# A change to a kernel

A Trainium2 kernel in Tile. Each change is traced through the code before it is run; then its result is given, and at the end why.

## The inputs

From the reference program:

~~~python
D_MODEL = 1024
BATCH = 1
SEQ = 256
DEPTH = 2
GRID_W = 64
CTX_LEN = 256
D_MIX = D_MODEL
N_HEADS_MLA = 8
QK_NOPE_DIM = 64
QK_ROPE_DIM = 32
QK_HEAD_DIM = QK_NOPE_DIM + QK_ROPE_DIM
V_HEAD_DIM = 64
Q_LORA_RANK = 384
KV_LORA_RANK = 256
D_ATTN = N_HEADS_MLA * V_HEAD_DIM
D_CONV = D_MIX // 4
CONV_WIDTH = 31
D_POOL = D_MIX // 4
POOL_WINDOWS = (2, 4, 8, 16)
POOL_GROUP_DIM = D_POOL // len(POOL_WINDOWS)
ROPE_THETA = 10000.0
Q_BLOCK = 128
OFF_Q = 0
OFF_KV = OFF_Q + Q_LORA_RANK
OFF_KR = OFF_KV + KV_LORA_RANK
OFF_CONV = OFF_KR + QK_ROPE_DIM
OFF_POOL = OFF_CONV + 2 * D_CONV
D_IN = OFF_POOL + D_POOL
N_GROUPS = 4
EXPERTS_PER_GROUP = 8
N_EXPERTS = N_GROUPS * EXPERTS_PER_GROUP
TOP_K_IN_GROUP = 2
D_EXPERT = D_MODEL // 4
LN_EPS = 1e-5
RMS_EPS = 1e-6
DEEPNORM_ALPHA = (2 * DEPTH) ** 0.25
DEEPNORM_BETA = (8 * DEPTH) ** -0.25
kernel_name = "hymba_mla_conformer_pool_hmoe_diffusion_trunk"
~~~

## The kernel

This version passes the check below. Parts that the changes do not touch are left out, as marked.

~~~python
import math
from contextlib import ExitStack
import concourse.bass as bass
import concourse.tile as tile
from concourse import mybir
from concourse.bass import ds
from concourse._compat import with_exitstack
FT = mybir.dt.float32
FR = mybir.dt.float32r
BF = mybir.dt.bfloat16
I32 = mybir.dt.int32
AF = mybir.ActivationFunctionType
OP = mybir.AluOpType
AX = mybir.AxisListType
D = 1024
L = 2
E = 32
NG, EG = 4, 8
H = 8
DE = 256
LN_EPS, RMS_EPS = 1e-5, 1e-6
ALPHA = (2 * L) ** 0.25
QSCALE = 1.0 / math.sqrt(96.0)
CAP = 64
RING = 6
FILL = ((0, 1, 1, 1, 1, 3), (4, 0, 0, 0))
PA = (0, 1)
VP = (5, 7, 9)
SPG = ((2, 4, 6, 10, 12, 14, 16, 18, 20), (2, 4, 6, 10, 12, 14, 16, 20))
SHARE = (0, 1)
@with_exitstack
def trunk(ctx: ExitStack, tc: tile.TileContext, a, out, dbg=None, cap=CAP):
    nc = tc.nc
    V, S, G, T = nc.vector, nc.scalar, nc.gpsimd, nc.tensor
    MP = bass.MemoryType.PSUM
    def dump(name, ap):
        if dbg is not None and name in dbg:
            nc.gpsimd.dma_start(dbg[name], ap)
    per = ctx.enter_context(tc.tile_pool(name="per", bufs=1))
    dr = ctx.enter_context(tc.tile_pool(name="dr", bufs=1, space=bass.MemoryType.DRAM))
    plan = []
    def ada_src(l, sec):
        w = a["w_ada"][l, :, sec * D:(sec + 1) * D].rearrange("(p j) c -> p j c", j=8)
        for jp in range(4):
            plan.append((("ada", l, sec, jp), w[:, 2 * jp:2 * jp + 2, :], (2, D)))
    def in_src(l):
        w = a["w_in"][l].rearrange("(p j) c -> p j c", j=8)
        for n, c0 in (("a", 672), ("g", 928), ("p", 1184)):
            plan.append(((n, l), w[:, :, c0:c0 + 256], (8, 256)))
    def inq_src(l):
        w = a["w_in"][l].rearrange("(p j) c -> p j c", j=8)
        for h in range(2):
            plan.append((("q", l, h), w[:, 4 * h:4 * h + 4, 0:384], (4, 384)))
    def ink_src(l):
        w = a["w_in"][l].rearrange("(p j) c -> p j c", j=8)
        for h in range(2):
            plan.append((("k", l, h), w[:, 4 * h:4 * h + 4, 384:672], (4, 288)))
    def uq_src(l):
        w = a["uq"][l].rearrange("(p j) c -> p j c", j=3)
        for h in range(2):
            plan.append((("uq", l, h), w[:, :, 512 * h:512 * h + 512], (3, 512)))
    def ukv_src(l):
        plan.append((("ukv", l), a["w_ukv"][l].rearrange("(p j) c -> p j c", j=2), (2, 1024)))
    def out_src(l):
        w = a["w_out"][l].rearrange("(b p) c -> p b c", p=128)
        for hf in range(2):
            for bb in (1, 0):
                plan.append((("out", l, hf, bb), w[:, 4 * bb:4 * bb + 4, 512 * hf:512 * hf + 512], (4, 512)))
    def expert(nm, l, pick):
        if nm == "wd":
            return [pick(a["w_down"][l]).rearrange("o (p j) c -> p (o j) c", j=2)]
        h = int(nm[1])
        return [pick(a[w][l]).rearrange("o (p j) c -> p (o j) c", j=8)[:, 4 * h:4 * h + 4, :]
                for w in ("w_gate", "w_up")]
    def exp_src(l):
        def piece(nm, key, pick):
            plan.append(((nm,) + key, lambda: expert(nm, l, pick), (2, 1024)))
        def pair(nm, i):
            for e in (2 * i, 2 * i + 1):
                piece(nm, (l, e), lambda w, e=e: w[e:e + 1])
        def picked(nm):
            piece(nm, ("v",), lambda w: w[ds(extra[0], 1)])
# ... lines 83 to 102 left out
        for key in ((0, 3), (0, 4), (0, 5)) if l == 0 else ((1, 4),):
# ... lines 104 to 111 left out
    issued, done_n, live = [0], [0], {}
    free, retired, extra = [], [], []
    def slot(t):
        free.append(t)
        pump()
    def pump():
        while issued[0] < len(plan) and free:
# ... lines 119 to 133 left out
            issued[0] += 1
    def get(key):
        return live[key][0]
    def done(key):
        assert plan[done_n[0]][0] == key, (key, plan[done_n[0]][0])
        t = live.pop(key)[1]
        done_n[0] += 1
        if not any(t is r for r in retired):
            free.append(t)
        pump()
    cpk = per.tile([128, 17], FT, name="cpk")
# ... lines 145 to 147 left out
    x = per.tile([128, 4, D], FT, name="x")
    cr = per.tile([128, 2178], FT, name="cr")
    cst = cr[:, 0:1154]
    rw = cr[:, 1154:2178].rearrange("p (k c) -> p k c", k=4)
    def first_loads():
        for t in range(4):
            nc.sync.dma_start(x[:, t, :], a["x" if t < 2 else "ctx"][0, 128 * (t % 2):128 * (t % 2) + 128, :])
    for k in range(RING):
        slot(per.tile([128, 2048], FT, name=f"ring{k}"))
# ... lines 157 to 160 left out
    def small(l):
        nc.scalar.dma_start(rw, a["rpack"][l])
        pk = per.tile([128, 655], FT, tag="ppack", name="ppack")
        nc.scalar.dma_start(pk, a["ppack"][l])
        P = {"gq": pk[:, 0:3], "gkv": pk[:, 3:5], "prm": pk[:, 5:75].rearrange("p (b k) -> p b k", b=2),
             "plw": pk[:, 75:331].rearrange("p (b c) -> p b c", b=2),
             "wr": pk[:, 331:619].rearrange("p (j c) -> p j c", j=8), "brb": pk[:, 619:655], "rows": rw}
        return P
    iot = per.tile([128, 512], FT, name="iot")
    G.iota(iot, pattern=[[1, 512]], base=1, channel_multiplier=0, allow_small_or_imprecise_dtypes=True)
    tokid = per.tile([128, 4], FT, name="tokid")
    G.iota(tokid, pattern=[[128, 4]], base=1, channel_multiplier=1, allow_small_or_imprecise_dtypes=True)
    ident = per.tile([128, 128], FT, name="ident")
    V.tensor_scalar(ident, iot[:, :128], tokid[:, 0:1], None, op0=OP.is_equal)
    upper = per.tile([128, 128], BF, name="upper")
    V.tensor_scalar(upper, iot[:, :128], tokid[:, 0:1], None, op0=OP.is_gt)
    ones = per.tile([128, 128], BF, name="ones")
    V.memset(ones, 1.0)
    scw = per.tile([128, 8, 38], FT, name="scw")
    V.memset(scw, 0.0)
    sg = per.tile([128, 2, 8], FT, name="sg")
# ... lines 182 to 185 left out
    d4 = per.tile([128, 4], FT, name="d4")
    G.iota(d4, pattern=[[-1, 4]], base=4, channel_multiplier=0, allow_small_or_imprecise_dtypes=True)
    d8 = per.tile([128, 8], FT, name="d8")
    G.iota(d8, pattern=[[-1, 8]], base=8, channel_multiplier=0, allow_small_or_imprecise_dtypes=True)
    caps = per.tile([128, 7], FT, name="caps")
    G.iota(caps, pattern=[[cap, 7]], base=cap, channel_multiplier=0, allow_small_or_imprecise_dtypes=True)
    nhalf = per.tile([128, 8], FT, name="nhalf")
    V.memset(nhalf, -0.5)
    def rsqrt(dst, src, n):
        G.tensor_tensor(dst, src, nhalf[:, :n], op=OP.pow)
    def big(tag, shape, dt, name):
        return per.tile(shape, dt, tag=tag, name=name)
    def blocks(tag, n, m, dt, name):
        na = (2048 if tag[0] == "c" else 3072) // m
        out_ = []
        for part, k in (("a", min(n, na)), ("b", n - na)):
            if k > 0:
                t = big(tag + part, [128, k, m], dt, name + part)
                out_ += [t[:, i, :] for i in range(k)]
        return out_
    PLACE = {1: (0, 0), 4: (0, 1), 2: (0, 2), 5: (0, 3), 0: (1, 0), 3: (1, 1)}
# ... lines 207 to 209 left out
    def ada_mm(l, sec, ps, j0, j1):
        k = PLACE[sec][1]
        for jq in range(j0, j1):
            w = get(("ada", l, sec, jq))
            for jj in range(2):
                j = 2 * jq + jj
                for q in range(4):
                    T.matmul(ps[32 * q:32 * q + 32, :256], scw[:, j, 6 - 2 * k:38 - 2 * k],
                             w[:, jj, q * 256:q * 256 + 256], start=(j == 0), stop=(j == 7),
                             skip_group_check=True, tile_position=(0, 32 * q))
            done(("ada", l, sec, jq))
    def ada_add(l, sec, ps):
        kind = PLACE[sec][0]
        if (l, kind) not in raw:
            raw[l, kind] = per.tile([128, 256], FT, name=f"raw{l}{kind}")
            V.tensor_copy(raw[l, kind], ps[:, :256])
        else:
            V.tensor_tensor(raw[l, kind], raw[l, kind], ps[:, :256], op=OP.add)
    def ada(l, sec, psum):
        ps = psum()
        ada_mm(l, sec, ps, 0, 4)
        ada_add(l, sec, ps)
    def ada_scales(l, rows, e):
        A = per.tile([128, 256], FT, tag="Arow", name="Arow", bufs=1)
        e.tensor_tensor(A, raw[l, 0], rows[:, 0, :], op=OP.add)
        e.tensor_scalar(A, A, onecol, None, op0=OP.add)
        e.tensor_tensor(A, A, rows[:, 2, :], op=OP.mult)
        return A
    def ada_rows(l, rows):
        A = per.tile([128, 256], FT, tag="Arow", name="Arow", bufs=1)
        B = per.tile([128, 256], FT, tag="Brow", name="Brow", bufs=1)
        V.scalar_tensor_tensor(A, raw[l, 0], onecol, rows[:, 0, :], op0=OP.add, op1=OP.add)
        V.tensor_tensor(B, A, rows[:, 3, :], op=OP.mult)
        V.tensor_tensor(B, B, raw[l, 1], op=OP.add)
        V.tensor_tensor(B, B, rows[:, 1, :], op=OP.add)
        V.tensor_tensor(A, A, rows[:, 2, :], op=OP.mult)
        return A, B
    def ada_channels(A, B):
        out_ = []
        for src in (A, B):
            t = per.tile([128, 8, 32], FT, tag="chan", name="chan", bufs=2)
            V.transpose(t, src.rearrange("p (pl j) -> p j pl", j=8))
            out_.append(t)
        return out_
    def row_to_all(dst, src, r, q0, nq):
        v = src.rearrange("(q r) c -> r q c", r=32)[r:r + 1, q0:q0 + nq]
        nc.sync.dma_start(dst.rearrange("p (q c) -> p q c", q=nq), v.to_broadcast([128, nq, 256]))
    def stats_chain(st, mv, rstd, nmr):
        V.bn_aggr(mv, st)
        V.tensor_scalar(rstd, mv[:, 1:2], LN_EPS, None, op0=OP.add)
        rsqrt(rstd, rstd, 1)
        V.scalar_tensor_tensor(nmr, mv[:, 0:1], -1.0, rstd, op0=OP.mult, op1=OP.mult)
    def mixing(l, P, norm):
        nq = 4 if l == 0 else 2
        NQ = 128 * nq
        ns = nq // 2
        with ExitStack() as cs:
            sb = cs.enter_context(tc.tile_pool(name=f"A{l}", bufs=1, reuse_waits="tile"))
            pp = cs.enter_context(tc.tile_pool(name=f"PA{l}", bufs=8, space=MP, reuse_waits="tile"))
            def psum():
                return pp.tile([128, 512], FT, tag="p", name="p")
            def t2(dt, n=512):
                return sb.tile([128, n], dt, tag="t2", name="t2", bufs=11)
            def wtile(dt):
                return sb.tile([128, 1024], dt, tag="w", name="w", bufs=4)
            lo_n = [0]
            def wsplit(src, n, eng=None):
                hv, lv = (wtile(FR)[:, :n].rearrange("p (a b) -> p a b", a=src.shape[1]) for _ in range(2))
                h_, l_ = (v if len(src.shape) == 3 else v.rearrange("p a (b c) -> p a b c", b=src.shape[2])
                          for v in (hv, lv))
                S.activation(h_, src, AF.Copy)
                lo_n[0] += 1
                (eng or (G if lo_n[0] in SPG[l] else V)).tensor_tensor(l_, src, h_.bitcast(FT), op=OP.subtract)
                return hv, lv
            def mm3(ps, lh, ll, rh, rl, start, stop):
                T.matmul(ps, lh, rh, start=start, stop=False, skip_group_check=True)
                T.matmul(ps, lh, rl, start=False, stop=False, skip_group_check=True)
                T.matmul(ps, ll, rh, start=False, stop=stop, skip_group_check=True)
# ... lines 288 to 302 left out
            hw = per.tile([128, 2, 33], FT, name="hw", tag="hw")
            V.tensor_scalar(hw[:, :, 0:31], prm[:, :, 0:31], 0.5, None, op0=OP.mult)
            V.tensor_scalar(hw[:, :, 31:33], prm[:, :, 32:34], 0.5, None, op0=OP.mult)
            A_, B_ = ada_rows(l, rows)
# ... lines 307 to 335 left out
            def proj_block(src, c):
                wh, wl = wsplit(src[:, :, c * 128:(c + 1) * 128], 1024)
                ps = psum()
                for j in range(8):
                    T.matmul(ps[:, :NQ], wh[:, j, :], hTh[j][:, :NQ], start=(j == 0), stop=False)
                    T.matmul(ps[:, :NQ], wh[:, j, :], hTl[j][:, :NQ], start=False, stop=False)
                    T.matmul(ps[:, :NQ], wl[:, j, :], hTh[j][:, :NQ], start=False, stop=(j == 7))
                return ps
# ... lines 344 to 361 left out
            def conv_taps(b, k0, k1):
                acc = accs[b][:, :NQ].rearrange("p (s c) -> p s c", c=256)
                for k in range(k0, k1):
                    uk = us[b][:, k:k + 542].rearrange("p (s c) -> p s c", c=271)[:, :ns, :256]
                    if k == 0:
                        V.tensor_scalar(acc, uk, hw[:, b, 0:1], prm[:, b, 31:32], op0=OP.mult, op1=OP.add)
                    else:
                        V.scalar_tensor_tensor(acc, uk, hw[:, b, k:k + 1], acc, op0=OP.mult, op1=OP.add)
            pus = [pu_[:, b, :544] for b in range(2)]
            W = 544 if l == 0 else 272
# ... lines 372 to 422 left out
            def rms_T(pss, width, nj, g, dst=None):
                nb = len(pss)
                ss = sb.tile([128, 4], FT, tag="ss", name="ss", bufs=2)
# ... lines 426 to 450 left out
            kr = sb.tile([128, 4, 32], FT, tag="kr", name="kr")
# ... lines 452 to 478 left out
            kt2 = sb.tile([128, 4, 512], FT, tag="kt2", name="kt2")
            KT = [cv1[1][:, 512 * k:512 + 512 * k] for k in range(4)] + [kt2[:, k, :] for k in range(4)]
            QT = [cv0[k][:, o + NQ * e:o + NQ * e + NQ] for k, o in ((1, 0), (0, 1024), (0, 0), (1, 1024))
# ... lines 482 to 495 left out
            def k_pair(hp):
                ps = psum()
                cols = slice(128 * hp, 128 * hp + 128)
                for j in range(2):
                    for n, (x1, x2) in enumerate(((wkh, kT[j][0]), (wkh, kT[j][1]), (wkl, kT[j][0]))):
                        T.matmul(ps, x1[:, j, cols], x2, start=(j == 0 and n == 0), stop=(j == 1 and n == 2))
                S.activation(KT[2 * hp][0:64, :], ps[0:64, :], AF.Copy)
                V.tensor_copy(KT[2 * hp + 1][64:128, :], ps[64:128, :])
            def q_pair(hp):
# ... lines 505 to 516 left out
                if hp % 2:
                    done(("uq", l, hp // 2))
            for hp in range(4):
                k_pair(hp)
# ... lines 521 to 528 left out
            cst = sb.tile([128, 4, 6], FT, tag="cst", name="cst")
            cmv = sb.tile([128, 4, 2], FT, tag="cmv", name="cmv")
            crs = sb.tile([128, 4], FT, tag="crs", name="crs")
            cps = []
            for t in range(nq):
# ... lines 534 to 537 left out
                V.bn_aggr(cmv[:, t, :], cst[:, t, :])
                cps.append(ps)
            V.tensor_scalar(crs[:, :nq], cmv[:, :nq, 1], LN_EPS, None, op0=OP.add)
            rsqrt(crs[:, :nq], crs[:, :nq], nq)
            cns = []
            for t in range(nq):
                n = t2(FT)
                V.tensor_scalar(n[:, :256], cps[t][:, :256], cmv[:, t, 0:1], crs[:, t:t + 1],
                                op0=OP.subtract, op1=OP.mult)
                cns.append(n)
            for b in range(2):
                ps = psum()
# ... lines 550 to 561 left out
            PS, PN, PT = {}, {}, {}
            sm = sb.tile([128, 8, 3, 4], FT, tag="sm", name="sm")
            def scores(h):
# ... lines 565 to 567 left out
                for t in range(2):
                    ps = psum()
                    T.matmul(ps, QT[h][:, t * 128:(t + 1) * 128], KT[h], start=True, stop=True)
                    PS[h].append(ps)
                if nq == 4:
                    ps = psum()
                    for t in range(2):
                        T.matmul(ps[:, t * 256:(t + 1) * 256], QT[h][:, 256 + t * 128:384 + t * 128],
                                 KT[h][:, 256:512], start=True, stop=True, skip_group_check=True)
                    PS[h].append(ps)
                for t in range(2):
                    V.tensor_reduce(sm[:, h, 0, t:t + 1], PS[h][t], op=OP.max, axis=AX.X)
# ... lines 580 to 596 left out
            def p_T(h):
                PT[h] = []
                for c in range(2):
# ... lines 600 to 607 left out
                    else:
                        V.tensor_copy(o, ps)
                    PT[h].append(o)
                if nq == 4:
                    ps = psum()
# ... lines 613 to 617 left out
                    S.activation(o, ps, AF.Copy)
                    PT[h].append(o)
            def pv(h):
                ps = psum()
# ... lines 622 to 638 left out
            def out_part(hf, bi):
                if bi == 0:
                    ops[hf] = [psum() for _ in range(nq)]
                bb = 1 - bi
                w = get(("out", l, hf, bb))
                parts = [wsplit(w[:, 2 * b2:2 * b2 + 2, :], 1024, V) for b2 in range(2)]
                order = [(b2, t) for b2 in range(2) for t in range(nq)]
                if hf == 1 and bi == 1:
                    order = [(b2, t) for t in range(nq) for b2 in range(2)]
                for b2, t in order:
                    wh, wl = parts[b2]
                    for k in range(2):
                        b = 4 * bb + 2 * b2 + k
                        mm3(ops[hf][t], mixh[b][:, t * 128:(t + 1) * 128], mixl[b][:, t * 128:(t + 1) * 128],
                            wh[:, k, :], wl[:, k, :], bi == 0 and b2 == 0 and k == 0,
                            bi == 1 and b2 == 1 and k == 1)
                done(("out", l, hf, bb))
            def bc_row(src, r, dst=None):
                tl = dst or [t2(FT) for _ in range(2)]
                for hf in range(2):
                    row_to_all(tl[hf], src, r, 2 * hf, 2)
                return tl
            def to_dram(r, nm):
                d = dr.tile([128, 256], FT, tag=nm, name=nm)
                nc.sync.dma_start(d, r)
                return d
            wrs, brs = [], []
            def router(A_, B_):
                cA, cB = ada_channels(A_, B_)
                wb = sb.tile([128, ns, 324], FT, tag="wb", name="wb")
# ... lines 669 to 672 left out
                for s in range(ns):
                    w_ = wb[:, s, 0:288].rearrange("p (j c) -> p j c", j=8)
                    V.tensor_tensor(w_, P["wr"], cA[:, :, SC2 + s:SC2 + s + 1].to_broadcast([128, 8, 36]), op=OP.mult)
                    wrs.append(w_)
                brs.append(wb[:ns, 0, 288:324])
                return cA, cB
            fill = {0: (0, 3), 2: (0, 4), 4: (0, 5)} if l == 0 else {2: (1, 4)}
# ... lines 680 to 682 left out
            for h in range(H):
# ... lines 684 to 696 left out
                if h == 5:
                    A_, B_ = ada_rows(l, rows)
                    dA = to_dram(A_, "dA")
            cA, cB = router(A_, B_)
            if l:
# ... lines 702 to 704 left out
                for t in range(nq):
                    for hf in range(2):
                        xs = x[:, t, hf * 512:(hf + 1) * 512]
                        V.scalar_tensor_tensor(xs, xs, ALPHA, lg_[0][hf], op0=OP.mult, op1=OP.mult)
                        V.scalar_tensor_tensor(xs, lg_[1][hf], ALPHA, xs, op0=OP.mult, op1=OP.add)
            gate = [bc_row(dA, G1 + s) for s in range(ns)]
            if ns == 2:
                dB = to_dram(B_, "dB")
                kt2 = sb.tile([128, 4, 512], FT, tag="kt2", name="kt2")
                ga = [bc_row(dA, SC2 + s, [kt2[:, 2 * s + k, :] for k in range(2)]) for s in range(ns)]
                be = [bc_row(dB, SC2 + s) for s in range(ns)]
            st = sb.tile([128, 4, 2, 6], FT, tag="st", name="st")
            for hf in range(2):
# ... lines 718 to 727 left out
                if hf == 0:
                    out_part(1, 0)
            h2h, h2l = (blocks(b, nq, D, FR, "h2") for b in ("c0", "c1"))
            lg = per.tile([128, 4, 36], FT, tag="lg", name="lg")
            h2_, hT_ = (blocks(b, nq, D, FT, "hn") for b in ("b0", "b1"))
            def exact(t):
                h2 = x[:, t, :]
                if ns == 2:
                    h2 = h2_[t]
                    for hf in range(2):
                        cols = slice(hf * 512, (hf + 1) * 512)
                        V.tensor_tensor(h2[:, cols], x[:, t, cols], ga[t // 2][hf], op=OP.mult)
                        (G if t in PA else V).tensor_tensor(h2[:, cols], h2[:, cols], be[t // 2][hf], op=OP.add)
                S.activation(h2h[t], h2, AF.Copy)
                (G if t % 2 else V).tensor_tensor(h2l[t], h2, h2h[t].bitcast(FT), op=OP.subtract)
            for t in range(nq):
                mv = sb.tile([128, 4], FT, tag="mv", name="mv", bufs=4)
# ... lines 745 to 748 left out
            def fill_ada(n):
                for _ in range(min(n, len(todo))):
                    l_, s_, j = todo.pop(0)
                    if j == 0:
                        held[s_] = psum()
                    ada_mm(l_, s_, held[s_], j, j + 1)
# ... lines 755 to 776 left out
            def rt(shape, nm):
                n = math.prod(shape)
                v = scr[:, so[0]:so[0] + n]
                so[0] += n
                if len(shape) == 2:
                    v = v.rearrange("p (a b) -> p a b", a=shape[0])
                elif len(shape) == 3:
                    v = v.rearrange("p (a b c) -> p a b c", a=shape[0], b=shape[1])
                return v
            def keep_(shape, nm, dt=FT):
                return per.tile([128] + shape, dt, tag=f"r_{nm}", name=nm)
# ... lines 788 to 809 left out
            for k in range(2):
# ... lines 811 to 818 left out
                if k == 0:
                    V.scalar_tensor_tensor(e8, ok, -3.0e38, e8, op0=OP.mult, op1=OP.add)
                o.append(ok)
                m.append(mk)
            m8 = rt([nb, 8], "m8")
            V.tensor_tensor(m8, o[0], o[1], op=OP.add)
# ... lines 825 to 858 left out
            C = keep_([nb, 4, 8], "C")
            G.tensor_tensor(C, g1b, c8[:, :, None, :].to_broadcast([128, nb, 4, 8]), op=OP.mult)
            info = keep_([nb, 16, 6], "info", FR)
            Cp = C.rearrange("p b g (i s) -> p b (g i) s", s=2)
            G.tensor_copy(info[:, :, :, 0], tokid[:, :nb, None].to_broadcast([128, nb, 16]))
# ... lines 864 to 876 left out
    def moe(l, h2h, h2l, mod, pos, cnt, C, info, dA):
        last = l == L - 1
        nb = 4 if l == 0 else 2
        ns = nb // 2
        with ExitStack() as cs:
            sb = cs.enter_context(tc.tile_pool(name=f"M{l}", bufs=1, reuse_waits="tile"))
            pp = cs.enter_context(tc.tile_pool(name=f"PM{l}", bufs=1, space=MP, reuse_waits="tile"))
            def pbank(tag):
                return pp.tile([128, 512], FT, tag=tag, name=tag, bufs=2)
            def gu_bank():
                return pp.tile([128, 512], FT, tag="gu", name="gu", bufs=2)
            def rt(shape, nm, dt=FT):
                return sb.tile([128] + shape, dt, tag=f"r_{nm}", name=nm)
            O_h, O_l = (big(b + "a", [128, 3, D], FR, "O") for b in ("b0", "b1"))
            xt_ = sb.tile([128, 8, 256], FT, tag="xt", name="xt")
            XTS = ([xt_[:, 0:4, :], xt_[:, 4:8, :]],
                   [big(b + "b", [128, 4, 256], FT, "xt") for b in ("b0", "b1")])
            GT, IW, XT, O = {}, {}, {}, {}
            def onehot(posv, n, tag="g"):
                g = sb.tile([128, nb, n, 64], FR, tag=tag, name=tag, bufs=1)
                V.tensor_tensor(g, iot[:, None, None, :64].to_broadcast([128, nb, n, 64]),
                                posv[:, :, :, None].to_broadcast([128, nb, n, 64]), op=OP.is_equal)
                return g.rearrange("p b s k -> p b (s k)")
            def slots(key, g, c0, infov):
                pi = pbank("y")
                for t in range(nb):
                    T.matmul(pi[:, :6], g[:, t, c0:c0 + 128], infov[:, t, :], start=(t == 0), stop=(t == nb - 1))
                iw = sb.tile([128, 8], FT, tag="iw", name="iw", bufs=4)
                S.activation(iw[:, :6], pi[:, :6], AF.Copy)
                V.tensor_tensor(iw[0:64, 6:7], iw[0:64, 1:2], iw[0:64, 3:4], op=OP.add)
                V.tensor_tensor(iw[64:128, 6:7], iw[64:128, 2:3], iw[64:128, 4:5], op=OP.add)
                IW[key] = iw
                gt = sb.tile([128, nb * 128], FR, tag="gt", name="gt", bufs=4)
                V.tensor_scalar(gt, iot[:, :nb * 128], iw[:, 0:1], None, op0=OP.is_equal)
                GT[key] = gt
            def gather(key, g, n, part):
                if key != "v":
                    XT[key] = XTS[key % 2]
                ps = pbank("x")
                for jj in range(2):
                    j = 2 * part + jj
                    for t in range(nb):
                        for k, h2 in enumerate((h2h, h2l)):
                            T.matmul(ps[:, jj * 256:jj * 256 + n], h2[t][:, j::8], g[:, t, :n],
                                     start=(t == 0 and k == 0), stop=(t == nb - 1 and k == 1), skip_group_check=True)
                o_, i_ = XT[key][part // 2][:, 2 * (part % 2):2 * (part % 2) + 2, :n], ps.rearrange("p (j c) -> p j c", j=2)[:, :, :n]
                if ns == 1:
                    for jj in range(2):
                        j = 2 * part + jj
                        sc_, sh_ = (m[:, j, SC2:SC2 + 1] for m in mod)
                        if jj:
                            S.activation(o_[:, jj], i_[:, jj], AF.Identity, bias=sh_, scale=sc_)
                        else:
                            V.tensor_scalar(o_[:, jj], i_[:, jj], sc_, sh_, op0=OP.mult, op1=OP.add)
                elif part % 2:
                    S.activation(o_, i_, AF.Copy)
                else:
                    V.tensor_copy(o_, i_)
            def half(gu, xt, o0, ws, h, halves):
                for j in range(4 * h, 4 * h + 4):
                    for s in halves:
                        T.matmul(gu[64 * s:64 * s + 64, :].rearrange("p (g c) -> p g c", g=2),
                                 xt[h][:, j % 4, o0 + 64 * s:o0 + 64 * s + 64],
                                 ws[s].rearrange("p g (j c) -> p g j c", j=4)[:, :, j % 4, :],
                                 start=(j == 0), stop=(j == 7), skip_group_check=True, tile_position=(0, 64 * s))
            def hidden(gu, R, tag="hd"):
                th = sb.tile([128, 256], FT, tag="th", name="th", bufs=1)
                hd = sb.tile([128, 256], FT, tag=tag, name="hd", bufs=1)
                S.activation(th[:R], gu[:R, 0:256], AF.Tanh, scale=0.5)
                V.scalar_tensor_tensor(hd[:R], th[:R], 1.0, gu[:R, 0:256], op0=OP.add, op1=OP.mult)
                V.tensor_tensor(hd[:R], hd[:R], gu[:R, 256:512], op=OP.mult)
                return hd
            def hid_T(hd, R):
                ps = pbank("y")
                for k in range(2):
                    T.transpose(ps[:, k * 128:k * 128 + R], hd[:R, k::2], ident[:R, :R])
                ht = sb.tile([128, 2, 128], FT, tag="ht", name="ht", bufs=1)
                S.activation(ht[:, :, :R], ps[:, :256].rearrange("p (k c) -> p k c", k=2)[:, :, :R], AF.Copy)
                return ht
            def down(key, ht, ws, halves, oh, ol, R):
                w = IW[key][:R, 6:7]
                for hf in range(2):
                    cols = slice(hf * 512, (hf + 1) * 512)
                    ps = pbank("d")
                    for k in range(2):
                        for s in halves:
                            T.matmul(ps[64 * s:64 * s + 64, :], ht[:, k, 64 * s:64 * s + 64],
                                     ws[s][:, k, cols], start=(k == 0), stop=(k == 1),
                                     skip_group_check=True, tile_position=(0, 64 * s))
                    S.activation(oh[:R, cols], ps[:R], AF.Copy, scale=w)
                    V.scalar_tensor_tensor(ol[:R, cols], ps[:R], w, oh[:R, cols].bitcast(FT),
                                           op0=OP.mult, op1=OP.subtract)
            def scatter(t, items, R, eng=(G, G), halves=(0, 1)):
                n = len(items)
                for hf in halves:
                    cols = slice(hf * 512, (hf + 1) * 512)
                    ps = pbank("y")
                    for i, key in enumerate(items):
                        for k in range(2):
                            T.matmul(ps, GT[key][:R, t * 128:(t + 1) * 128], O[key][k][:R, cols],
                                     start=(i == 0 and k == 0), stop=(i == n - 1 and k == 1))
                    tm = sb.tile([128, 512], FT, tag="tm", name="tm", bufs=3)
                    V.tensor_tensor(tm, ps, g2[t // 2][hf], op=OP.mult)
                    eng[hf].tensor_tensor(x[:, t, cols], x[:, t, cols], tm, op=OP.add)
            NP = E // 2
            def ln_rows(c0, n):
                r_ = [sb.tile([128, 256 * n], FT, tag="lnb", name="lnb", bufs=2) for _ in range(2)]
                for t_, r in zip(r_, (LN1G, LN1B)):
                    row_to_all(t_, a["rpack"][l, :, 2, :], r, c0, n)
                return r_
            def residual(r_, c0, n):
# ... lines 988 to 991 left out
                for t in range(nb):
                    e, xs = G if t % 2 else V, x[:, t, cols]
                    if ns == 2:
                        e.tensor_tensor(xs, xs, r_[0], op=OP.mult)
                        e.tensor_tensor(xs, xs, r_[1], op=OP.add)
                    else:
                        V.scalar_tensor_tensor(xs, xs, ALPHA, r_[0], op0=OP.mult, op1=OP.mult)
                        V.scalar_tensor_tensor(xs, r_[1], ALPHA, xs, op0=OP.mult, op1=OP.add)
            def gate2():
                n = 2 * ns
                tl = [sb.tile([128, 256 * n], FT, tag="lnb", name="lnb", bufs=2) for _ in range(2)]
                for k, t_ in enumerate(tl):
                    row_to_all(t_, dA, G2 + k * (ns - 1), 2 * k * (2 - ns), n)
                v = [t_[:, 512 * hf:512 * hf + 512] for t_ in tl for hf in range(ns)]
                return [v[2 * s_:2 * s_ + 2] for s_ in range(ns)]
            r_ = ln_rows(0, 2 * ns)
            more_ = sb.tile([128, 2048], FT, tag="slot", name="slot")
            slot(more_)
            def hot(q):
                return onehot(pos[:, :, 4 * q:4 * q + 4], 4)
            g_ = hot(0)
            ov = sb.tile([128, 32, (128 * nb) // cap - 1], FT, tag="xv", name="ov")
# ... lines 1014 to 1020 left out
            def left():
                V.tensor_scalar(rem, cnt, -float(cap), None, op0=OP.add)
                V.tensor_scalar(posr, pos, -float(cap), None, op0=OP.add)
            def number(ei):
                return nc.values_load(ei[0:1, 0:1], min_val=0, max_val=E - 1)
            def pick():
                e1, mx1, ei, d32 = rt([32], "e1"), rt([1], "mx1"), rt([1], "ei", I32), rt([32], "d32")
                V.tensor_scalar(d32, iot[:, 0:32], -1.0, 33.0, op0=OP.mult, op1=OP.add)
                V.tensor_reduce(mx1, rem, op=OP.max, axis=AX.X)
                V.tensor_scalar(e1, rem, mx1, None, op0=OP.is_equal)
                V.tensor_tensor(e1, e1, d32, op=OP.mult)
                V.tensor_reduce(mx1, e1, op=OP.max, axis=AX.X)
                V.tensor_scalar(e1, e1, mx1, None, op0=OP.is_equal)
                V.tensor_scalar(mx1, mx1, -1.0, 32.0, op0=OP.mult, op1=OP.add)
                V.tensor_copy(ei, mx1)
                return e1, ei
            def weights(ei, ws):
                ev = number(ei)
                for nm, v in zip(("g0", "g1", "wd"), ws):
                    src = expert(nm, l, lambda w: w[ds(ev, 1)])
                    n = 2 // len(src)
                    for k, w in enumerate(src):
                        nc.gpsimd.dma_start(v[:, k * n:k * n + n].rearrange("p a (j c) -> p (a j) c", c=w.shape[2]), w)
            def pass_in(e1, xs):
                eb = e1[:, None, :].to_broadcast([128, nb, 32])
                t32, pv2, wv = rt([nb, 32], "t32"), rt([nb, 2], "pv2"), rt([nb, 1], "wv")
                inf = rt([nb, 6], "inf", FR)
                V.memset(pv2, 0.0)
                V.tensor_tensor(t32, posr, eb, op=OP.mult)
                V.tensor_reduce(pv2[:, :, 0], t32, op=OP.add, axis=AX.X)
                V.tensor_tensor(t32, C.rearrange("p b g e -> p b (g e)"), eb, op=OP.mult)
                V.tensor_reduce(wv[:, :, 0], t32, op=OP.add, axis=AX.X)
                for k in (0, 5):
                    V.tensor_copy(inf[:, :, k], tokid[:, :nb])
                for k in (1, 2):
                    V.tensor_copy(inf[:, :, k:k + 1], wv)
                for k in (3, 4):
                    V.tensor_tensor(inf[:, :, k:k + 1], wv, inf[:, :, 1:2].bitcast(FT), op=OP.subtract)
                V.scalar_tensor_tensor(rem, e1, -float(cap), rem, op0=OP.mult, op1=OP.add)
                V.scalar_tensor_tensor(posr, eb, -float(cap), posr, op0=OP.mult, op1=OP.add)
                go = onehot(pv2, 2, "go")
                slots("o", go, 0, inf)
                for part in range(4):
                    gather(xs, go, 64, part)
            def pass_hidden(w0, w1, xs):
                gu = gu_bank()
                for h, w in enumerate((w0, w1)):
                    half(gu, XT[xs], 0, [w], h, (0,))
                return hidden(gu, 64, "xv")
            def pass_out(hd, wd, oh, ol):
                ht = hid_T(hd, 64)
                down("o", ht, [wd], (0,), oh, ol, 64)
                O["o"] = (oh, ol)
                for t in range(nb):
                    scatter(t, ("o",), 64)
            def xv_rows():
                xv = sb.tile([128, 8, 64], FT, tag="xv", name="xv")
                XT["v"] = [xv[:, 0:4, :], xv[:, 4:8, :]]
            st = sb.tile([128, 4, 2, 6], FT, tag="st", name="st")
            def sum_up():
                for t in range(nb):
                    for hf in range(2):
                        V.bn_stats(st[:, t, hf, :], x[:, t, hf * 512:(hf + 1) * 512])
            def further(n0):
                with tc.If(nov > n0):
                    if n0 == 0:
                        left()
                    with tc.For_i(0, nov - n0, 1):
                        e1, ei = pick()
                        ws = [big(b + "a", [128, 2, 1024], FT, "wv") for b in ("b0", "b1")]
                        ws.append(sb.tile([128, 2, D], FT, tag="xt", name="wd"))
                        weights(ei, ws)
                        oh, ol = (big(b + "b", [128, D], FR, "ov") for b in ("b0", "b1"))
                        xv_rows()
                        pass_in(e1, "v")
                        pass_out(pass_hidden(ws[0], ws[1], "v"), ws[2], oh, ol)
                    sum_up()
            if last:
                left()
                e1_, ei_ = pick()
                extra.append(number(ei_))
                xv_rows()
                slot(sb.tile([128, 2048], FT, tag="fw", name="fw"))
            def part_half(gu, i, h):
                es = [(f"g{h}", l, e) for e in (2 * i, 2 * i + 1)]
                half(gu, XT[i // 2], 128 * (i % 2), [get(e) for e in es], h, (0, 1))
                for e in es:
                    done(e)
                return gu
            def pair_slots(q):
                for k in range(2):
                    slots(2 * q + k, g_, 128 * k, info[:, :, 2 * q + k, :])
            units = []
            def scatters(n):
                for _ in range(min(n, len(units))):
                    t, hf, keys = units.pop(0)
                    scatter(t, keys, 128, halves=(hf,))
            order = ExitStack()
            order.enter_context(tc.manual_schedule(engines={mybir.EngineType.PE}))
            for part in range(4):
                gather(0, g_, 256, part)
            pair_slots(0)
            g_ = hot(1)
            gu_next = part_half(gu_bank(), 0, 0)
            for i in range(NP):
                q, odd = divmod(i, 2)
                more = q + 1 < NP // 2
                if i == NP - 2 and not last:
                    retired.append(more_)
                es = (2 * i, 2 * i + 1)
                gu = gu_next
                hd = hidden(part_half(gu, i, 1), 128)
                def feed(k):
                    if more:
                        gather(q + 1, g_, 256, 2 * odd + k)
                if odd:
                    scatters(nb // 2)
                else:
                    feed(0)
                ht = hid_T(hd, 128)
                if odd:
                    feed(0)
                if i + 1 < NP:
                    gu_next = part_half(gu_bank(), i + 1, 0)
                if odd:
                    scatters(nb // 2)
                    feed(1)
                oh, ol = O_h[:, i % 3, :], O_l[:, i % 3, :]
                down(i, ht, [get(("wd", l, e)) for e in es], (0, 1), oh, ol, 128)
                for e in es:
                    done(("wd", l, e))
                O[i] = (oh, ol)
                if not odd:
                    scatters(nb // 2)
# ... lines 1155 to 1160 left out
                if i < ns - 1 + 2 * (2 - ns):
                    c0, n = 2 * i, 2 * ns
                    residual(r_, c0, n)
                    if ns == 1 and i == 0:
                        r_ = ln_rows(2, 2)
                    else:
                        g2 = gate2()
                if odd and more:
                    units += [(t, hf, (i - 1, i)) for t in range(nb) for hf in range(2)]
                if last and i == VP[0]:
                    pass_in(e1_, "v")
                if last and i == VP[1]:
                    hv = pass_hidden(get(("g0", "v")), get(("g1", "v")), "v")
                    done(("g0", "v"))
                    done(("g1", "v"))
                if last and i == VP[2]:
                    pass_out(hv, get(("wd", "v")), O_h[:, (i + 1) % 3, :], O_l[:, (i + 1) % 3, :])
                    done(("wd", "v"))
            order.close()
            for hf in range(2):
                for t in range(nb):
                    scatter(t, (NP - 2, NP - 1), 128, eng=(V, G), halves=(hf,))
            sum_up()
            if last:
                fw = sb.tile([128, 2, D], FT, tag="fw", name="fw")
                for k, r in enumerate((LN2G, LN2B)):
                    row_to_all(fw[:, k, :], a["rpack"][l, :, 2, :], r, 0, 4)
            else:
                ada(1, 2, lambda: pbank("x"))
            further(1 if last else 0)
            mv = per.tile([128, 4, 4], FT, tag="mvx", name="mvx")
            for t in range(nb):
                stats_chain(st[:, t], mv[:, t, 0:2], mv[:, t, 2:3], mv[:, t, 3:4])
            if last:
                for t in range(nb):
                    for hf in range(2):
                        cols = slice(hf * 512, (hf + 1) * 512)
                        o_t = sb.tile([128, 512], FT, tag="tm", name="o_t", bufs=3)
# ... lines 1199 to 1206 left out
                        nc.sync.dma_start(out[0, t * 128:(t + 1) * 128, cols], o_t)
        return lambda t: S.activation(x[:, t, :], x[:, t, :], AF.Identity, bias=mv[:, t, 3:4], scale=mv[:, t, 2:3])
    norm = None
    for l in range(L):
        if dbg is not None and "stop" in dbg and dbg["stop"] <= 2 * l:
            return
        P = small(l)
        r = mixing(l, P, norm)
        if dbg is not None and "stop" in dbg and dbg["stop"] <= 2 * l + 1:
            return
        norm = moe(l, *r)
_INS = ["x", "c", "ctx", "c_ctx", "w_ada", "b_ada", "w_in", "g_q", "w_uq", "g_kv", "w_ukv", "conv_w", "conv_b",
        "conv_ln_g", "conv_ln_b", "pool_w", "pool_scale", "w_out", "ln1_g", "ln1_b", "w_router_group",
        "b_router_group", "w_router_expert", "b_router_expert", "w_gate", "w_up", "w_down", "ln2_g", "ln2_b"]
_DIRECT = ["x", "ctx", "w_ada", "w_in", "w_ukv", "w_out", "w_gate", "w_up", "w_down"]
# ... lines 1222 to 1246 left out
        def put(t, r, row):
            rp[l, r::32, t, :] = row.reshape(4, 256)
# ... lines 1249 to 1271 left out
def _shape_constants():
# ... lines 1273 to 1276 left out
    def ang(p):
        v = p.astype(np.float32)[:, None] * inv[None, :].astype(np.float32)
        return np.concatenate([v, v], -1)
    g = np.concatenate([ang(t // gw), ang(t % gw)], -1)
    sign = np.tile(np.concatenate([-np.ones(8), np.ones(8)]), 2).astype(np.float32)
# ... lines 1282 to 1300 left out
def kernel(**inputs):
# ... lines 1302 to 1308 left out
    for k, v in vals.items():
        arrays[f"in_{k}_dram"] = v
        args[k] = nc.dram_tensor(f"in_{k}_dram", v.shape, _mybir.dt.from_np(v.dtype), kind="ExternalInput").ap()
    out = nc.dram_tensor("out_0_dram", (1, 256, D), FT, kind="ExternalOutput").ap()
# ... lines 1313 to 1317 left out
~~~

## The check

Each version is built for the chip and then run in the instruction-level simulator with its race detector on. The run must end, and the outputs must be finite and agree with the reference within bounds. A version can fail by a data race, a semaphore race, a deadlock, NaN or inf, wrong values, a read of memory that it has not written, or a refusal by the build. The simulator fills memory that was never written with NaN and refuses most reads of bytes that still belong to an earlier tile. Tile gives a tile its slot at its first write; tiles of one tag take their slots in the order in which the code first writes them, while other ready work may be reordered; a deadlock over slots is found when the kernel is built.

## Change 1, to the kernel above

~~~diff
--- before.py
+++ after.py
@@ -901,12 +901,13 @@
                 pi = pbank("y")
                 for t in range(nb):
                     T.matmul(pi[:, :6], g[:, t, c0:c0 + 128], infov[:, t, :], start=(t == 0), stop=(t == nb - 1))
-                iw = sb.tile([128, 8], FT, tag="iw", name="iw", bufs=4)
+                own = last and key == "o"
+                iw = sb.tile([128, 8], FT, tag="iwo" if own else "iw", name="iw", bufs=1 if own else 4)
                 S.activation(iw[:, :6], pi[:, :6], AF.Copy)
                 V.tensor_tensor(iw[0:64, 6:7], iw[0:64, 1:2], iw[0:64, 3:4], op=OP.add)
                 V.tensor_tensor(iw[64:128, 6:7], iw[64:128, 2:3], iw[64:128, 4:5], op=OP.add)
                 IW[key] = iw
-                gt = sb.tile([128, nb * 128], FR, tag="gt", name="gt", bufs=4)
+                gt = sb.tile([128, nb * 128], FR, tag="gto" if own else "gt", name="gt", bufs=1 if own else 4)
                 V.tensor_scalar(gt, iot[:, :nb * 128], iw[:, 0:1], None, op0=OP.is_equal)
                 GT[key] = gt
             def gather(key, g, n, part):
@@ -1041,7 +1042,7 @@
                     n = 2 // len(src)
                     for k, w in enumerate(src):
                         nc.gpsimd.dma_start(v[:, k * n:k * n + n].rearrange("p a (j c) -> p (a j) c", c=w.shape[2]), w)
-            def pass_in(e1, xs):
+            def pass_in(e1):
                 eb = e1[:, None, :].to_broadcast([128, nb, 32])
                 t32, pv2, wv = rt([nb, 32], "t32"), rt([nb, 2], "pv2"), rt([nb, 1], "wv")
                 inf = rt([nb, 6], "inf", FR)
@@ -1060,19 +1061,15 @@
                 V.scalar_tensor_tensor(posr, eb, -float(cap), posr, op0=OP.mult, op1=OP.add)
                 go = onehot(pv2, 2, "go")
                 slots("o", go, 0, inf)
-                for part in range(4):
-                    gather(xs, go, 64, part)
+                return go
             def pass_hidden(w0, w1, xs):
                 gu = gu_bank()
                 for h, w in enumerate((w0, w1)):
                     half(gu, XT[xs], 0, [w], h, (0,))
                 return hidden(gu, 64, "xv")
-            def pass_out(hd, wd, oh, ol):
-                ht = hid_T(hd, 64)
+            def pass_out(ht, wd, oh, ol):
                 down("o", ht, [wd], (0,), oh, ol, 64)
                 O["o"] = (oh, ol)
-                for t in range(nb):
-                    scatter(t, ("o",), 64)
             def xv_rows():
                 xv = sb.tile([128, 8, 64], FT, tag="xv", name="xv")
                 XT["v"] = [xv[:, 0:4, :], xv[:, 4:8, :]]
@@ -1092,8 +1089,12 @@
                         weights(ei, ws)
                         oh, ol = (big(b + "b", [128, D], FR, "ov") for b in ("b0", "b1"))
                         xv_rows()
-                        pass_in(e1, "v")
-                        pass_out(pass_hidden(ws[0], ws[1], "v"), ws[2], oh, ol)
+                        go = pass_in(e1)
+                        for part in range(4):
+                            gather("v", go, 64, part)
+                        pass_out(hid_T(pass_hidden(ws[0], ws[1], "v"), 64), ws[2], oh, ol)
+                        for t in range(nb):
+                            scatter(t, ("o",), 64)
                     sum_up()
             if last:
                 left()
@@ -1115,6 +1116,34 @@
                 for _ in range(min(n, len(units))):
                     t, hf, keys = units.pop(0)
                     scatter(t, keys, 128, halves=(hf,))
+            kept, steps = {}, {}
+            def step(i, place, f):
+                steps.setdefault((i, place), []).append(f)
+            def run(i, place):
+                for f in steps.get((i, place), ()):
+                    f()
+            def one_pass():
+                def v_in():
+                    kept["go"] = pass_in(e1_)
+                def v_hidden():
+                    kept["hd"] = pass_hidden(get(("g0", "v")), get(("g1", "v")), "v")
+                    done(("g0", "v"))
+                    done(("g1", "v"))
+                def v_T():
+                    kept["ht"] = hid_T(kept["hd"], 64)
+                def v_out():
+                    pass_out(kept["ht"], get(("wd", "v")), O_h[:, (VP[2] + 1) % 3, :], O_l[:, (VP[2] + 1) % 3, :])
+                    done(("wd", "v"))
+                step(VP[0], "end", v_in)
+                step(VP[1], "end", v_hidden)
+                step(VP[2], "hidden", v_T)
+                step(VP[2], "end", v_out)
+                for k in range(4):
+                    step(VP[0] + 1 + k // 2, ("hidden", "turned")[k % 2], lambda k=k: gather("v", kept["go"], 64, k))
+                    step(VP[2] + 1, ("hidden", "turned")[k % 2],
+                         lambda k=k: scatter(k // 2, ("o",), 64, halves=(k % 2,)))
+            if last:
+                one_pass()
             order = ExitStack()
             order.enter_context(tc.manual_schedule(engines={mybir.EngineType.PE}))
             for part in range(4):
@@ -1137,7 +1166,9 @@
                     scatters(nb // 2)
                 else:
                     feed(0)
+                run(i, "hidden")
                 ht = hid_T(hd, 128)
+                run(i, "turned")
                 if odd:
                     feed(0)
                 if i + 1 < NP:
@@ -1167,15 +1198,7 @@
                         g2 = gate2()
                 if odd and more:
                     units += [(t, hf, (i - 1, i)) for t in range(nb) for hf in range(2)]
-                if last and i == VP[0]:
-                    pass_in(e1_, "v")
-                if last and i == VP[1]:
-                    hv = pass_hidden(get(("g0", "v")), get(("g1", "v")), "v")
-                    done(("g0", "v"))
-                    done(("g1", "v"))
-                if last and i == VP[2]:
-                    pass_out(hv, get(("wd", "v")), O_h[:, (i + 1) % 3, :], O_l[:, (i + 1) % 3, :])
-                    done(("wd", "v"))
+                run(i, "end")
             order.close()
             for hf in range(2):
                 for t in range(nb):
~~~

### Trace

1. The diff, hunk by hunk.
 - `slots`: for key "o" in the last layer, `iw` and `gt` move to tags "iwo" and "gto", bufs=1.
 - `pass_in` loses its four gathers and returns `go`.
 - `pass_out` takes `ht` rather than `hd`. The `hid_T` call and the scatters leave it.
 - `further`: the same calls are written out in the loop body.
 - New `steps`, `step`, `run`, `one_pass`, filled only if `last`. They touch tags "go", "xv", "ht", banks "x", "y", "d", "gu", and O rows.
 - Main loop: `run(i, "hidden")` before `hid_T(hd, 128)`, `run(i, "turned")` after it, and `run(i, "end")` in place of the three `if last` blocks.

2. Tags "iwo" and "gto". In the last layer nb = 2, so `gto` is 256 × 4 = 1024 B and `iwo` is 32 B per partition. The pool total cannot be formed, since shapes are left out (lines 1014 to 1020). Who writes "iwo" before it is read? `S.activation(iw[:, :6], ...)` writes columns 0 to 5, then column 6 is written in two partition halves. `down` reads `IW[key][:R, 6:7]` with R = 64, all of it written. The second user is `further(1)`, whose tiles come after the last read by the scatters at i = 10. One slot is enough there.

3. Schedule with VP = (5, 7, 9), last layer only.
 - k = 0, 1: gathers at i = 6, "hidden" and "turned".
 - k = 2, 3: gathers at i = 7, "hidden" and "turned".
 - `v_in` at 5 "end", `v_hidden` at 7 "end", `v_T` at 9 "hidden", `v_out` at 9 "end".
 - Scatters at i = 10: k = 0 and 2 at "hidden" (t = 0 and 1, half 0), k = 1 and 3 at "turned" (half 1).
 The lambdas bind `k=k`, so no late binding occurs. Both t and both halves are covered once each.

4. Does `gather("v", ...)` find its rows? `xv_rows()` runs before the loop in `if last:` and sets `XT["v"]`; parts 0 to 3 fill `XT["v"][part // 2]` at columns 2*(part % 2). `half` at the end of i = 7 reads all 8 after the four gathers are written. Data is complete. `go` has its own tag with bufs=1 and its readers end at i = 7, while the next `go` is in `further`. This closes.

5. Tag "xv", bufs=1: `ov`, then `xv`, then the hidden tile `hd` of `pass_hidden`. Does `hd` wait on something behind itself? The first write of `hd` is the `scalar_tensor_tensor` after the `half` matmuls, which are the last readers of `xv`. PE reads of `xv` come before in program order. The hidden tile is then held from 7 "end" to the transposes at 9 "hidden", and the next "xv" user is in `further`. It closes.

6. "gu" banks, bufs=2. At 7 "end" one bank holds `gu_next` for i = 8 (half 0 done), the other goes to `pass_hidden`, whose reads by S and V end it without any later PE work. The bank for i = 9 is asked for in i = 8 after that. It closes.

7. O rows. `v_out` writes slot (9 + 1) % 3 = 1 at the end of i = 9. The next writer of slot 1 is `down(10)`, since 10 % 3 = 1. The scatters that read `O["o"]` run at 10 "hidden" and 10 "turned", ahead of `down(10)` in the code. So the write of `down(10)` comes after those reads, and no cycle arises there.

8. Tag "ht". `hid_T` has `ht = sb.tile([128, 2, 128], FT, tag="ht", name="ht", bufs=1)`: one slot, whatever the key. At i = 9 the order of code is now:
 - `run(9, "hidden")`: `kept["ht"] = hid_T(kept["hd"], 64)`. The activation writes v's `ht` and takes the only slot.
 - `ht = hid_T(hd, 128)`: the activation for pair 9 is the first write of a second "ht" tile.
 - `down(9, ht, ...)`: its matmuls read `ht[:, k, ...]` of the second tile.
 - `run(9, "end")`: `pass_out(kept["ht"], ...)` calls `down("o", ht, ...)`, which reads v's tile.
 Is v's tile free before the second one's first write? Its release depends on all its accessors, and the last of these are the matmuls of `down("o")` at the end of i = 9. So pair 9's activation waits for `down("o")` on the tensor engine.

9. Can `down("o")` go ahead of `down(9)`? The loop runs inside `tc.manual_schedule(engines={mybir.EngineType.PE})`, so the tensor engine keeps the order of code, with `down(9)` first. The chain is:
 - pair 9's `S.activation(ht[:, :, :R], ...)` waits for v's slot;
 - the slot waits for `down("o")` on PE;
 - `down("o")` stands behind `down(9)` on PE;
 - `down(9)` waits for pair 9's `ht`.
 That is a closed cycle. Could the two tiles be of different sizes or tags and so not share? `hid_T` takes no tag argument and both calls use the same pool `sb`. Could `v_T` and `v_out` be at different trips? Both use `VP[2]` = 9, and `v_out` is at "end", after `hid_T(hd, 128)`.

10. Did the old order have this? There `pass_out` made `ht` and used it in `down("o")` at the end of i = 9, after `down(9)` had read its own. Each "ht" tile was used up before the next was written. The new split is what spans two.

11. Remaining places. In `further`, `hid_T` and `down` stay adjacent. In layer 0, `steps` is empty and `run` does nothing, so layer 0 is unchanged. The "y" bank: v's transposes take one of two banks and the activation empties it without waiting on any later PE work, so no extra cycle forms. Lines 1155 to 1160 are left out, and nothing in the cycle rests on them.

12. Weighing. The cycle over the single "ht" slot holds on every schedule, since first writes of one tag follow the code and PE order is fixed. Slot deadlocks are found when the kernel is built, so this should come before any run. The added 1056 B is a minor unknown. The forecast is a deadlock at i = 9 of the last layer.

Verdict before the run: it deadlocks (chance of passing: 3 in 100).

### Result

The version deadlocked.

~~~text
DeadlockException: Deadlock detected!
Tile fw_8177 (needed by I-8178, InstDMACopy from kernel.py::256) is waiting for a slot of tag 'fw' (without tag= or offset=, a tile's tag is its name) of pool 'M1' (bufs=1); all of that tag's slots are held by fw_6461.
Tile g_7608 (needed by I-7609, InstTensorTensor from kernel.py::897) is waiting for a slot of tag 'g' (without tag= or offset=, a tile's tag is its name) of pool 'M1' (bufs=1); all of that tag's slots are held by g_7389.
Tile ht_7528 (needed by I-7529, InstActivation from kernel.py::955) is waiting for a slot of tag 'ht' (without tag= or offset=, a tile's tag is its name) of pool 'M1' (bufs=1); all of that tag's slots are held by ht_7523.
If the tiles on a line above must be live at the same time, raise bufs= for their tag or give some of them another tag.
  line 1336, in kernel: with tile.TileContext(nc) as tc:
~~~

## Trying a fix

Steps 8 and 9 found this fault: `ht_7528` is pair 9's tile, wanted by `InstActivation` I-7529, and `ht_7523` is v's, holding the one slot of 'ht' in 'M1'. The g_7608 and fw_8177 lines likely follow from it. v's tile needs another slot; that of "go" is idle by then.

~~~diff
--- before.py
+++ after.py
@@ -948,9 +948,9 @@
                 V.tensor_tensor(hd[:R], hd[:R], gu[:R, 256:512], op=OP.mult)
                 return hd
-            def hid_T(hd, R):
+            def hid_T(hd, R, tag="ht"):
                 ps = pbank("y")
                 for k in range(2):
                     T.transpose(ps[:, k * 128:k * 128 + R], hd[:R, k::2], ident[:R, :R])
-                ht = sb.tile([128, 2, 128], FT, tag="ht", name="ht", bufs=1)
+                ht = sb.tile([128, 2, 128], FT, tag=tag, name="ht", bufs=1)
                 S.activation(ht[:, :, :R], ps[:, :256].rearrange("p (k c) -> p k c", k=2)[:, :, :R], AF.Copy)
                 return ht
@@ -1131,5 +1131,5 @@
                     done(("g1", "v"))
                 def v_T():
-                    kept["ht"] = hid_T(kept["hd"], 64)
+                    kept["ht"] = hid_T(kept["hd"], 64, "go")
                 def v_out():
                     pass_out(kept["ht"], get(("wd", "v")), O_h[:, (VP[2] + 1) % 3, :], O_l[:, (VP[2] + 1) % 3, :])
~~~

The last reads of `go` are the gathers at i = 7, ahead of v's transposes at i = 9, so its slot opens without later tensor work; the next "go" tile is in `further`, after `down("o")`. Pair 9 then has "ht" to itself. Both tiles take 1024 B with nb = 2, so the patch adds no space. What remains is the change's own 1056 B for "gto" and "iwo" in a pool of unknown total, and any second fault hidden behind the first. Chance of passing: 85 in 100.

The patched version passed the check.

The run confirms that v's tile in the "go" slot opens the cycle, and that the change's 1056 B for "gto" and "iwo" fit beside it; it does not show the result on a chip, where the patched version was not run. The patch cures the fault for the check. All the split calls keep their new places, no overlap is given up, and the printed lines show no second place to mend.

## Why change 1 failed

The rule: a tile's slot opens only after its last use. So while every slot of a tag is held, work that needs the tag's next tile must not stand ahead of the use that would open a slot, on an engine with fixed order. Here that work is `down(9)`, and the use is `down("o")`. It comes from the message (all slots held), `bufs=1` and `tc.manual_schedule`. Before the change `pass_out` made and read v's tile together, after pair 9's `down`, so no two "ht" tiles were live at once.

On a chip. The build stops while the instructions are being ordered, so no program exists and nothing reaches a chip.

The trace in hindsight. The forecast was right, and by the real cause. Steps 8 and 9 decided it and hold: two "ht" tiles in one slot, and the tensor engine's fixed order.

Recounted: `gto` is 256 × 4 = 1024 B and `iwo` 8 × 4 = 32 B, 1056 B together; (9 + 1) % 3 = 1 and 10 % 3 = 1.

Step 2 left the pool total open. The patched version keeps both new tags and passed, so they fit. Step 10 rightly names what protected the older order.

To carry over. When a helper's call is split from its reader and moved to an earlier place in a loop, list every other tile of its tag that is first written between the two places, by that helper or by other code. Compare the tag's `bufs` with the tiles then live, under the fixed order of the engine that releases them.
